# A change to a kernel

A Trainium2 kernel in raw Bass. Each change is traced through the code before it is run; then its result is given, and at the end why.

## The inputs

From the reference program:

~~~python
D_MODEL = 1024
BATCH = 1
SEQ = 512
DEPTH = 2
DEC_BATCH = 1
DEC_SEQ = 32
PAST_LEN = 256
CHUNK = 64
HEAD_DIM = 64
N_HEADS_A = 8
N_HEADS_B = 8
WIDTH_A = N_HEADS_A * HEAD_DIM
WIDTH_B = N_HEADS_B * HEAD_DIM
MIX_WIDTH = WIDTH_A + WIDTH_B
IDX_HEADS = 8
IDX_DIM = 64
TOPK_MAX = 256
Q_BLOCK = 128
N_BUCKETS = 32
T5_MAX_DISTANCE = 128
D_FF = 2816
CONV_WIDTH = 3
EPS = 1e-6
PROJ_SPLITS = (WIDTH_A, WIDTH_A, WIDTH_A, WIDTH_B, WIDTH_B, WIDTH_B, IDX_HEADS * IDX_DIM, IDX_DIM, IDX_HEADS)
PROJ_WIDTH = 3 * WIDTH_A + 3 * WIDTH_B + IDX_HEADS * IDX_DIM + IDX_DIM + IDX_HEADS
kernel_name = "hybrid_stickbreaking_dsa_convffn_step"
_drawn_inputs = setup_inputs
def setup_inputs(seed: int = 0) -> dict:
    key = jax.random.key(seed)
    ks = jax.random.split(key, 20)
    f32 = jnp.float32
    nrm = lambda k, shape, s=1.0: jax.random.normal(k, shape, f32) * s
    return {
        "x_prompt": nrm(ks[0], (BATCH, SEQ, D_MODEL)),
        "x_sample": nrm(ks[1], (DEC_BATCH, DEC_SEQ, D_MODEL)),
        "cache_a_k": nrm(ks[2], (DEPTH, DEC_BATCH, PAST_LEN, N_HEADS_A, HEAD_DIM)),
        "cache_a_v": nrm(ks[3], (DEPTH, DEC_BATCH, PAST_LEN, N_HEADS_A, HEAD_DIM)),
        "cache_b_k": nrm(ks[4], (DEPTH, DEC_BATCH, PAST_LEN, N_HEADS_B, HEAD_DIM)),
        "cache_b_v": nrm(ks[5], (DEPTH, DEC_BATCH, PAST_LEN, N_HEADS_B, HEAD_DIM)),
        "cache_idx_k": nrm(ks[6], (DEPTH, DEC_BATCH, PAST_LEN, IDX_DIM)),
        "state_ffn_conv": nrm(ks[7], (DEPTH, DEC_BATCH, CONV_WIDTH - 1, 2 * D_FF)),
        "rel_bias": nrm(ks[8], (N_BUCKETS, N_HEADS_B), 0.5),
        "norm1": 1.0 + nrm(ks[9], (DEPTH, D_MODEL), 0.01),
        "w_in": nrm(ks[10], (DEPTH, D_MODEL, PROJ_WIDTH), D_MODEL ** -0.5),
        "q_norm": 1.0 + nrm(ks[11], (DEPTH, HEAD_DIM), 0.01),
        "k_norm": 1.0 + nrm(ks[12], (DEPTH, HEAD_DIM), 0.01),
        "w_out": nrm(ks[13], (DEPTH, MIX_WIDTH, D_MODEL), MIX_WIDTH ** -0.5),
        "norm2": 1.0 + nrm(ks[14], (DEPTH, D_MODEL), 0.01),
        "w_up": nrm(ks[15], (DEPTH, D_MODEL, 2 * D_FF), D_MODEL ** -0.5),
        "conv_w": nrm(ks[16], (DEPTH, CONV_WIDTH, 2 * D_FF), CONV_WIDTH ** -0.5),
        "conv_b": nrm(ks[17], (DEPTH, 2 * D_FF), 0.01),
        "w_down": nrm(ks[18], (DEPTH, D_FF, D_MODEL), D_FF ** -0.5),
    }
def setup_inputs(seed=0):
    import zlib
    import numpy as np
    out = dict(_drawn_inputs(seed))
    spreads = {}
    factors = {'q_norm': 8.0, 'k_norm': 6.074, 'norm2': 3.924, 'conv_b': 4.445}
    for name, (base, spread) in spreads.items():
        noise = np.random.default_rng([zlib.crc32(name.encode()), seed]).standard_normal(out[name].shape)
        drawn = base * np.exp(spread * noise) if base else spread * noise
        out[name] = __import__('jax').numpy.asarray(drawn.astype(out[name].dtype))
    for name, factor in factors.items():
        out[name] = (out[name] * factor).astype(out[name].dtype)
    return out
~~~

## The kernel

This version passes the check below. Parts that the changes do not touch are left out, as marked.

~~~python
from contextlib import ExitStack
import math
import numpy as np
import concourse.bass as bass
from concourse import mybir
F32 = mybir.dt.float32
F32R = mybir.dt.float32r
BF16 = mybir.dt.bfloat16
ALU = mybir.AluOpType
ACT = mybir.ActivationFunctionType
P = 128
DM, SEQ, DEPTH, DEC, PAST = 1024, 512, 2, 32, 256
CHUNK, HD, NH, IDX_HEADS = 64, 64, 8, 8
DFF = 2816
EPS = 1e-6
N_BUCKETS, T5_MAX = 32, 128
TOK = SEQ + DEC
HALF = TOK // 2
KT = DM // P
PAIRS = NH // 2
QB = SEQ // P
KS = PAST + DEC
SKB = 3
TOPK_P = min(256, SEQ // 4)
TOPK_S = min(256, (PAST + DEC) // 4)
FT = DFF // P
PARTS = [8, 8, FT - 16]
UFT = 2 * FT
BIG = float(2.0 ** 100)
OUTSIDE = -3.0e38
TAKEN = -3.35e38
TAKEN_MAX = -3.2e38
EARLY = 3
AHEAD = KT - 2
X_CHUNKS = 4
LINE = 640
REL0 = 511
ZCAP = 40.0
COLS = [SEQ - c * P for c in range(QB)]
WOFF = [sum((b + 1) * P for b in range(c)) for c in range(QB + 1)]
def t5_bucket_of(rel):
    half, exact = N_BUCKETS // 2, N_BUCKETS // 4
    base = half if rel > 0 else 0
    n = abs(rel)
    if n < exact:
        return base + n
    large = exact + int(np.float32(np.log(np.float32(n / exact)) / np.float32(math.log(T5_MAX / exact)))
                        * np.float32(half - exact))
    return base + min(large, half - 1)
def constants():
    k, q = np.arange(P)[:, None], np.arange(P)[None, :]
    ident = (k == q)
    f = np.stack([ident, np.ones((P, P)), (k // HD == q // HD), (k + q == P - 1)]).astype(np.float32)
    neg = np.stack([-(k >= q).astype(np.float32), -np.ones((P, P))]).astype(np.float32)
    rep = (k % DEC == q % DEC) & (k < DEC)
    b = np.stack([ident, np.where(k >= q, -BIG, 0.0), rep]).astype(np.float32)
    hot = np.zeros((N_BUCKETS, LINE), np.float32)
    for r in range(LINE):
        hot[t5_bucket_of(r - REL0), r] = 1.0
    return f, neg, b, hot
class Events:
    def __init__(self, sem, keys, by=1):
        self.sem = sem
        self.nth = {k: (i + 1) * by for i, k in enumerate(keys)}
        assert len(self.nth) == len(keys) and keys
        self.per_layer = len(keys) * by
    def at(self, layer, key, this_layer=True):
        return layer * self.per_layer + (self.per_layer * this_layer + self.nth[key])
    def last(self, layer, key):
        return layer * self.per_layer + self.nth[key]
def product(kind, i):
    return [("G", kind, i, 0), ("G", kind, i, 1)]
B_TILES = [(h, b) for h in range(NH) for b in range(QB)] + [("s", 0), ("s", 1)]
# ... lines 74 to 77 left out
    def take():
        half = halves.pop(0)
        if half[3] == 1:
            leave.append(("E", *half[1:3]))
        return [half]
    def left():
        unit = leave.pop(0)
        if unit[1] in ("ak", "bv"):
            turn.append(("T", *unit[1:]))
        return [unit]
    def turned():
        return [turn.pop(0)] if turn else []
# ... lines 90 to 146 left out
def schedule():
# ... lines 148 to 175 left out
        last = part == len(PARTS) - 1
# ... lines 177 to 192 left out
    for st in s:
# ... lines 194 to 202 left out
    return units, out
def ring_before(i, n, slots, total=None):
    if i >= slots:
        return True, i - slots
    return False, max(j for j in range(n) if j % slots == i % slots)
def trunk(nc, io, out):
    units, steps = schedule()
    NU = len(units)
    unit_no = {u: n for n, u in enumerate(units)}
    RAW, SPLIT = 2, 2
# ... lines 213 to 221 left out
    with ctx:
        def sb(name, shape, dt=F32):
            return ctx.enter_context(nc.sbuf_tensor(name, shape, dt))
        def sem(name):
            return ctx.enter_context(nc.semaphore(name))
# ... lines 227 to 229 left out
        with ExitStack() as early:
            def eb(name, shape, dt=F32):
                return early.enter_context(nc.sbuf_tensor(name, shape, dt))
# ... lines 233 to 235 left out
        with ExitStack() as pro:
            x_nat = pro.enter_context(nc.sbuf_tensor("x_nat", [P, QB, DM], F32))
            xs_nat = pro.enter_context(nc.sbuf_tensor("xs_nat", [DEC, DM], F32))
# ... lines 239 to 258 left out
        ident, ones, head_ones, anti = (cf[:, i, :] for i in range(4))
# ... lines 260 to 262 left out
        with ExitStack() as same:
            work = same.enter_context(nc.sbuf_tensor("work", [P, WOFF[QB]], F32))
        sp_lo = sb("sp_lo", [P, WOFF[QB]], F32R)
        wts = sb("wts", [P, WOFF[QB]])
        prob = sb("prob", [P, 2, SEQ])
# ... lines 268 to 270 left out
        sq = sb("sq", [P, 2, TOK])
        nraw = sb("nraw", [P, TOK])
        rows = sb("rows", [P, QB, P])
        rows_s = sb("rows_s", [DEC, P])
        iw_nat = sb("iw_nat", [P, QB + 1, IDX_HEADS])
        gains = sb("gains", [P, 2, KT])
        qk_gain = sb("qk_gain", [P, 2])
        par = sb("par", [P, 6, UFT])
        top8 = sb("top8", [P, QB - 1, 8])
        stat = sb("stat", [P, 4, 4])
        tails = sb("tails", [P, 4, UFT])
        par_nat = cache[0:UFT].rearrange("p a b -> p (a b)")[:, 0:6 * P].rearrange("p (a c) -> p a c", a=6)
        tail_nat = rows[0:UFT]
        one_c = sb("one_c", [P, 1])
        cr_f32 = wts[:, LINE:LINE + 2 * P].rearrange("p (a c) -> p a c", a=2)
        cb_f32 = work[:, LINE:LINE + 3 * P].rearrange("p (a c) -> p a c", a=3)
        U = TOK + 4
        ubuf = {"ua": work[:, 0:U], "ug": work[:, U:2 * U]}
        u_both = work[:, 0:2 * U].rearrange("p (k u) -> p k u", k=2)
        state_in = par[:, 4:6, :].rearrange("p s (k f) -> p f k s", k=2)
        tail_at = [tails[:, 2 * g:2 * g + 2, :].rearrange("p s (k f) -> p f k s", k=2) for g in range(2)]
        cbuf = {"ua": wts[:, 0:U - 2], "ug": wts[:, U:2 * U - 2]}
        g_ps = [ctx.enter_context(nc.psum_tensor(f"g_ps{i}", [P, 2, 512], F32)) for i in range(2)]
        a_pair = [ctx.enter_context(nc.psum_tensor(f"a_ps{i}", [P, 2, 512], F32)) for i in range(2)]
        a_ps = [a_pair[i // 2][:, i % 2, :] for i in range(4)]
        slots = g_ps + a_pair
        def gslot(key):
            return slots[slot_of[key]]
        line_dram = nc.dram_tensor("bias_line", (NH, LINE), F32, kind="Internal").ap()
        def ev(name, keys, by=1):
            return Events(sem(name), keys, by)
        loaded = [ev(f"loaded{i}", [n for n in range(NU) if n % RAW == i], 16) for i in range(RAW)]
        hi_done = ev("hi_done", list(range(NU)))
        lo_done = ev("lo_done", list(range(NU)))
        g_full = ev("g_full", ends)
        g_free = [ev(f"g_free{i}", slot_uses[i]) for i in range(4)]
        par_in = ev("par_in", ["p"], 16 * 5)
        gains_in = ev("gains_in", ["g"], 32)
        cache_in = {k: ev("cache_in_" + k, ["k"], 32 if k == "i" else 16) for k in "abi"}
        vcache_in = {k: ev("vcache_in_" + k, ["v"], 16) for k in "ab"}
        x_keys = [st for st in steps if st[0] == "X"]
        x_split = ev("x_split", x_keys)
        x_new = ev("x_new", [("wo", m) for m in range(KT)] + [("wd", m) for m in range(3 * KT)])
# ... lines 314 to 316 left out
        sqx_done = ev("sqx_done", [("R", 1), ("R", 2)])
        r_full = ev("r_full", [st for st in steps if st[0] == "R"])
        v_done = ev("v_done", norms)
        y_done = ev("y_done", norms)
        r_done = ev("r_done", norms)
        e_done = ev("e_done", [st for st in steps if st[0] == "E"])
# ... lines 323 to 326 left out
        kc_done = ev("kc_done", ["i", "a", "b"])
        IB = QB + 1
        itiles = [(p, e, b) for p in range(PAIRS) for e in range(2) for b in range(1, IB)]
        def score_of(b):
            if b == QB:
                return score[0:DEC, WOFF[QB] - P:]
            return score[:, WOFF[b] - P:WOFF[b + 1] - P]
        i_full = ev("i_full", itiles)
        i_relu = ev("i_relu", itiles)
        i_add = ev("i_add", itiles)
        tk_done = ev("tk_done", ["p", "s"])
        heads = list(range(NH))
        az_full = ev("az_full", heads + ["s"])
        a_min = ev("a_min", [(h, j) for h in heads for j in (1, 2, 0)] + [("s", 0), ("s", 1)])
        a_ln = ev("a_ln", [(h, j) for h in heads for j in (1, 2, 0)] + [("s", 0), ("s", 1)])
        z_keys = [(h, j) for h in heads for j in (1, 2, 0)]
        s_hi = ev("s_hi", z_keys)
        s_lo = ev("s_lo", [(h, j) for h in heads for j in (1, 2)])
        s_lo0 = ev("s_lo0", heads)
        a_sp = ev("a_sp", [(h, j) for h in heads for j in (1, 2, 0)] + [("s", 0), ("s", 1)])
        as_full = ev("as_full", heads + ["s"])
        a_w = ev("a_w", heads + ["s"])
        o_full = ev("o_full", [("a", h) for h in heads] + [("a", "s")] + [("b", h) for h in heads] + [("b", "s")])
        o_out = ev("o_out", [("a", h) for h in heads] + [("a", "s")] + [("b", h) for h in heads] + [("b", "s")])
        btiles = B_TILES
        bl_full = ev("bl_full", btiles)
        b_max = ev("b_max", btiles)
        b_exp = ev("b_exp", btiles)
        b_rcp = ev("b_rcp", btiles)
        b_nrm = ev("b_nrm", btiles)
        bt_full = ev("bt_full", btiles)
        bt_out = ev("bt_out", btiles)
        o_hi = ev("o_hi", list(range(KT)))
        o_split = ev("o_split", list(range(KT)))
        c_tap = ev("c_tap", [(n, f) for f in range(FT) for n in ("ua", "ug")])
        c_done = ev("c_done", [(n, f) for f in range(FT) for n in ("ua", "ug")])
        silu = ev("silu", list(range(FT)))
        a_prod = ev("a_prod", list(range(FT)))
        a_hi = ev("a_hi", list(range(FT)))
        a_lo = ev("a_lo", list(range(FT)))
        tail_nat_done = ev("tail_nat_done", ["t"])
        tail_out = ev("tail_out", ["t"], 64)
        spacer = sem("spacer")
        pro_in = sem("pro_in")
        pro_x = [sem(f"pro_x{i}") for i in range(X_CHUNKS)]
        pro_bias = sem("pro_bias")
        pro_line = sem("pro_line")
        pro_set = sem("pro_set")
        pro_turn = sem("pro_turn")
        pro_turned = sem("pro_turned")
        bias_tiles = [(strip[:, h, :], SEQ) for h in range(NH)] + [(bias_s[:, g, :], KS) for g in range(2)]
# ... lines 378 to 382 left out
        def gview(key, parts=P):
            return gslot(key)[0:parts, :, 0:HALF]
        def halves(ap):
            return ap.rearrange("p (a b) -> p a b", a=2)
        def unit_shape(n):
            kind, i = units[n]
            if kind == "ik":
                return KT, HD + IDX_HEADS
            if kind == "wd":
                return PARTS[i // KT], P
            return KT, P
        def unit_source(l, n):
# ... lines 395 to 405 left out
            else:
                W = NH * HD
# ... lines 408 to 413 left out
        def q_slot(kind, p):
            return q_use.index((kind, p)) % 2
        def k_slot(kind, p):
            return k_use.index((kind, p)) % 2
        def rows_source(kind, p):
            if (kind, p) == ("bv", PAIRS - 1):
                return prob_f(0)
            if kind in ("av", "bv"):
                return (nraw, vb)[p % 2][:]
            return k_t[:, k_slot(kind, p), :]
        def z_view(c):
            bank, off = [(0, 0), (1, 0), (2, 0), (1, COLS[1])][c]
            return a_ps[bank][:, off:off + COLS[c]]
        def w_view(t, c):
            off = [0, 512, 1024, 512 + COLS[1]][c]
            return t[:, off:off + COLS[c]]
        ZB = [(0, 512), (512, 512), (1024, 256)]
        SPLIT_W = [512, COLS[1], 256]
        sp_hi = act_hi[:, PAIRS:KT, :].rearrange("p a b -> p (a b)")
        def prob_f(j):
            return prob[:].rearrange("p a b -> p (a b)")[:, 0:TOK] if j % 2 == 0 else nraw[:]
        sq_keys = list(sq_done.nth)
        def sq_slot(key):
            return sq[:, sq_keys.index(key) % 2, :]
        def turn_ps(i):
            return (a_ps[2], a_ps[3], g_ps[0][:, 0, :], g_ps[1][:, 0, :])[i % 4]
        def x_high(act, which, j):
            act.activation(prob_f(j), x_t[:, j, :], ACT.Copy, scale=gains[:, which - 1, j:j + 1])
            act.drain()
            act.activation(h_hi[:, j, :], prob_f(j), ACT.Copy).then_inc(xg_done.sem, 1)
        def x_low(pool, j):
            pool.tensor_tensor(h_lo[:, j, :], prob_f(j), h_hi[:, j, :].bitcast(F32), ALU.subtract).then_inc(x_split.sem, 1)
        def squares(dve, j):
            part, total = sq[:, 0, :], sq[:, 1, :]
            if j == 0:
                dve.tensor_tensor(total, x_t[:, 0, :], x_t[:, 0, :], ALU.mult)
            else:
                dve.tensor_tensor(part, x_t[:, j, :], x_t[:, j, :], ALU.mult)
                dve.drain()
                dve.tensor_tensor(total, total, part, ALU.add)
            dve.drain()
            if j == KT - 1:
                dve.sem_inc(sqx_done.sem, 1)
        def x_low(pool, j):
            pool.tensor_tensor(h_lo[:, j, :], prob_f(j), h_hi[:, j, :].bitcast(F32), ALU.subtract).then_inc(x_split.sem, 1)
        def freed(eng, key):
            eng.sem_inc(g_free[slot_of[key]].sem, 1)
        row_keys = list(rows_out.nth)
        def prev_rows(eng, l, kind, p):
            i = row_keys.index((kind, p) if kind != "ik" else ("ik",))
            if i:
                eng.wait_ge(rows_out.sem, rows_out.at(l, row_keys[i - 1]))
            else:
                eng.wait_ge(tail_out.sem, tail_out.last(l, "t"))
        def idx_shape(b):
            return (b * P, (b + 1) * P, P) if b < QB else (SEQ, KS, DEC)
        def b_width(t):
            return KS if t[0] == "s" else (t[1] + 1) * P
        o_keys = list(o_full.nth)
        def o_high(j):
            return act_lo[:, (j + KT // 2) % KT, :]
        def f_place(f):
            part = 0
            while f >= PARTS[part]:
                f -= PARTS[part]
                part += 1
            return part, f
        def v_product(pe, l, w, h):
            p = h // 2
            if h == 0:
                pe.wait_ge(t_done.sem, t_done.at(l, ("T", w + "v", PAIRS - 1)))
            key = o_keys[o_keys.index((w, h)) - 1]
            if o_keys.index((w, h)):
                pe.wait_ge(o_out.sem, o_out.at(l, key))
            for c in range(QB):
                mm = pe.matmul(a_ps[3][:, c * P:SEQ], v_nat[:, c, p * P:(p + 1) * P], w_view(wts, c), start=(c == 0), stop=(c == QB - 1), skip_group_check=True)
            mm.then_inc(o_full.sem, 1)
        def user_done(eng, l, kind, p, now=True):
            def w(e, key):
                eng.wait_ge(e.sem, e.at(l, key, now))
# ... lines 494 to 505 left out
        def q_free(eng, l, kind, p):
            same, m = ring_before(q_use.index((kind, p)), len(q_use), 2)
            user_done(eng, l, *q_use[m], now=same)
        def k_free(eng, l, kind, p):
            same, m = ring_before(k_use.index((kind, p)), len(k_use), 2)
            user_done(eng, l, *k_use[m], now=same)
        def topk_rounds(dve, l):
            prompt = [(P, score_of(b), excl[:, WOFF[b]:WOFF[b + 1]]) for b in range(1, QB)]
            sample = [(DEC, score_of(QB), excl_s[:])]
            dve.wait_ge(bl_full.sem, bl_full.last(l, ("s", 1)))
            for b in range(1, QB):
                dve.memset(score_of(b)[0:CHUNK, b * P + CHUNK:(b + 1) * P], OUTSIDE)
# ... lines 518 to 533 left out
        def o_evac(dve, l, w, h):
            dve.wait_ge(o_full.sem, o_full.at(l, (w, h)))
            if (w, h) == ("a", 0):
                dve.wait_ge(g_full.sem, g_full.last(l, ("G", "wd", 3 * KT - 1)))
            t0 = 0 if w == "a" else PAIRS
            if h == "s":
                for e in range(2):
                    r = slice(e * HD, (e + 1) * HD)
                    src = a_ps[3][r, 0:PAIRS * 64].rearrange("p (t e q) -> p t e q", t=PAIRS, e=2)[:, :, e, :]
                    dve.tensor_copy(o_t[r, t0:t0 + PAIRS, SEQ:TOK], src)
            else:
                r = slice((h % 2) * HD, (h % 2 + 1) * HD)
                dve.tensor_copy(o_t[r, t0 + h // 2, 0:SEQ], a_ps[3][r, :])
            dve.drain()
            dve.sem_inc(o_out.sem, 1)
        block = ctx.enter_context(nc.Block())
        @block.sync
        def _(sp):
# ... lines 552 to 574 left out
            with sp.Fori(0, DEPTH) as l:
                for st in steps:
                    k = st[0]
                    if k == "L":
                        n = st[1]
                        same, m = ring_before(n, NU, RAW)
                        sp.wait_ge(lo_done.sem, lo_done.at(l, m, same))
                        sp.sem_inc(spacer, 1)
                        kt, c = unit_shape(n)
                        sp.dma_start(raw[:, n % RAW, 0:kt, 0:c], unit_source(l, n)).then_inc(loaded[n % RAW].sem, 16)
                    elif k == "LG":
                        sp.wait_ge(xg_done.sem, xg_done.at(l, ("X", 1, KT - 1)))
                        sp.sem_inc(spacer, 1)
                        sp.wait_ge(r_done.sem, r_done.last(l, ("bk", PAIRS - 1)))
                        sp.sem_inc(spacer, 1)
                        sp.dma_start(gains[:], io["gains"][l]).then_inc(gains_in.sem, 16)
                        sp.dma_start(qk_gain[:], io["qk_gain"][l]).then_inc(gains_in.sem, 16)
                    elif k == "LK":
                        w = st[1]
                        if w == "i":
                            sp.wait_ge(g_full.sem, g_full.last(l, ("par",)))
                            sp.sem_inc(spacer, 1)
                            src = io["cache_idx_k"][l][0].rearrange("(t p) d -> p t d", p=P)
# ... lines 598 to 851 left out
        def _(pe):
# ... lines 853 to 857 left out
            for j in range(KT):
# ... lines 859 to 863 left out
                for t in range(QB):
                    pe.transpose(g[:, 0, t * P:(t + 1) * P], x_nat[:, t, j * P:(j + 1) * P], ident)
                pe.transpose(g[:, 1, 0:DEC], xs_nat[:, j * P:(j + 1) * P], ident[0:DEC, 0:DEC]).then_inc(pro_full, 1)
            pe.wait_ge(pro_free, KT)
            pe.wait_ge(pro_line, 16 * (2 * NH + 1))
            for i, (b, w) in enumerate(bias_tiles):
                if i >= 4:
                    pe.wait_ge(pro_turned, i - 3)
                pe.matmul(turn_ps(i)[:, 0:w], anti, b, start=True, stop=True).then_inc(pro_turn, 1)
            pe.wait_ge(pro_turned, len(bias_tiles))
            for s in (i_full, az_full, as_full, o_full, bl_full, bt_full, r_full):
                pe.sem_inc(s.sem, s.per_layer)
            with pe.Fori(0, DEPTH) as l:
                for st in steps:
                    k = st[0]
                    if st[:3] in use_no:
                        g = gslot(st[:3])
                        if not (k == "G" and st[3] == 1):
# ... lines 882 to 884 left out
                            if slot == 2 and turn == 0:
                                pe.wait_ge(v_done.sem, v_done.at(l, ("R", 2)))
                            elif slot == 3 and turn == 0:
                                pe.wait_ge(o_out.sem, o_out.at(l, ("b", "s")))
                                pe.wait_ge(bt_out.sem, bt_out.at(l, ("s", 1)))
                            else:
                                pe.wait_ge(g_free[slot].sem, g_free[slot].at(l, mine[turn - 1], turn > 0))
                    if k == "G":
                        n = unit_no[(st[1], st[2])]
# ... lines 894 to 896 left out
                        if st[3] == 0:
                            pe.wait_ge(lo_done.sem, lo_done.at(l, n))
                        for j in range(st[3] * kt // 2, (st[3] + 1) * kt // 2):
                            xh, xl = h_hi[:, j, :], h_lo[:, j, :]
# ... lines 901 to 904 left out
                            if kind == "wd":
                                xh, xl = act_hi[:, j, :], act_lo[:, j, :]
                                if i % KT == 0:
                                    pe.wait_ge(a_lo.sem, a_lo.at(l, sum(PARTS[:i // KT]) + j))
                            if kind == "wo":
                                xh, xl = o_high(j), act_hi[:, j, :]
                                if i < 2:
                                    pe.wait_ge(o_split.sem, o_split.at(l, j))
                            for a in range(2):
                                mov = slice(a * HALF, (a + 1) * HALF)
# ... lines 915 to 938 left out
                    elif k == "R":
                        if st[1] == 1:
                            pe.wait_ge(g_free[2].sem, g_free[2].last(l, slot_uses[2][-1]))
                            pe.wait_ge(sqx_done.sem, sqx_done.at(l, st))
                        else:
                            pe.wait_ge(b_exp.sem, b_exp.at(l, btiles[-1]))
                            pe.wait_ge(sqx_done.sem, sqx_done.at(l, st))
                        for a in range(2):
                            mm = pe.matmul(a_ps[a][:, 0:HALF], ones, sq[:, 1, a * HALF:(a + 1) * HALF], start=True, stop=True)
# ... lines 948 to 954 left out
                    elif k == "T":
                        kind, p = st[1], st[2]
                        if kind == "bk":
                            pe.wait_ge(r_done.sem, r_done.at(l, ("bk", p)))
                            pe.sem_inc(spacer, 1)
                        else:
                            pe.wait_ge(e_done.sem, e_done.at(l, ("E", kind, p)))
                            pe.sem_inc(spacer, 1)
                        c = HD + IDX_HEADS if kind == "ik" else P
                        src = rows_source(kind, p)[0:c]
                        for t in range(QB):
                            pe.transpose(g[:, 0, t * P:t * P + c], src[:, t * P:(t + 1) * P], ident[0:c, 0:c])
                        pe.transpose(g[0:DEC, 1, 0:c], src[:, SEQ:TOK], ident[0:c, 0:c]).then_inc(g_full.sem, 1)
                    elif k == "tail":
                        pe.wait_ge(a_hi.sem, a_hi.at(l, FT - 1))
# ... lines 970 to 973 left out
                    elif k == "IDX":
                        p = st[1]
                        pe.wait_ge(e_done.sem, e_done.at(l, ("E", "iq", p)))
                        if p == 0:
                            pe.wait_ge(ikdup.sem, l * ikdup.per_layer + 2 * ikdup.per_layer)
                            pe.wait_ge(kc_done.sem, kc_done.at(l, "i"))
                            pe.wait_ge(o_out.sem, o_out.last(l, ("b", "s")))
                            pe.wait_ge(v_done.sem, v_done.at(l, ("R", 1)))
                            pe.wait_ge(g_free[3].sem, g_free[3].last(l, slot_uses[3][-1]))
                        for e in range(2):
                            for b in range(1, IB):
# ... lines 985 to 989 left out
                                keys = ik_t[:, 0:w] if b < QB else iks_t[:, 0:w]
                                pe.matmul(a_ps[i % 4][0:nq, 0:w], q_pad[:, q_slot("iq", p), e, q0:q0 + nq], keys, start=True, stop=True).then_inc(i_full.sem, 1)
                    elif k == "AZ":
                        h = st[1]
                        p, e = divmod(h, 2)
                        pe.wait_ge(e_done.sem, e_done.at(l, ("E", "ak", p)))
                        if h == 0:
                            pe.wait_ge(i_relu.sem, i_relu.at(l, itiles[-1]))
# ... lines 998 to 1005 left out
                    elif k == "AS":
                        h = st[1]
                        pe.wait_ge(a_sp.sem, a_sp.at(l, (h, 1)))
                        last = w_view(work, QB - 1)
                        pe.matmul(z_view(3), neg_tri, last, start=False, stop=False, skip_group_check=True)
                        for c in (2, 1, 0):
                            if c == 2:
                                pe.wait_ge(s_lo.sem, s_lo.at(l, (h, 2)))
                            if c == 0:
                                pe.wait_ge(s_lo0.sem, s_lo0.at(l, h))
                            z = z_view(c)
                            pe.matmul(z[:, (3 - c) * P:], neg_ones, last, start=False, stop=False, skip_group_check=True)
# ... lines 1018 to 1026 left out
                    elif k in ("ASZ", "ASS", "ASV"):
                        zs = [a_ps[0][:, 0:256], a_ps[0][:, 256:512], a_ps[1][0:DEC, 0:256]]
                        if k == "ASZ":
                            pe.wait_ge(a_w.sem, a_w.at(l, NH - 1))
                            pe.wait_ge(kc_done.sem, kc_done.at(l, "a"))
                            pe.wait_ge(vcache_in["a"].sem, vcache_in["a"].at(l, "v"))
                            for kb in range(SKB):
# ... lines 1034 to 1040 left out
                        elif k == "ASS":
                            pe.wait_ge(a_sp.sem, a_sp.at(l, ("s", 1)))
                            sps = [work[:, 0:256], work[:, 256:512], work[0:DEC, 512:768]]
                            pe.matmul(zs[0], neg_tri, sps[0], start=False, stop=False, skip_group_check=True)
# ... lines 1045 to 1047 left out
                            pe.matmul(zs[1], neg_ones[0:DEC, :], sps[2], start=False, stop=True, skip_group_check=True)
                            pe.matmul(zs[2], neg_tri[0:DEC, 0:DEC], sps[2], start=False, stop=True, skip_group_check=True).then_inc(as_full.sem, 1)
                        else:
                            pe.wait_ge(a_w.sem, a_w.at(l, "s"))
                            pe.wait_ge(o_out.sem, o_out.at(l, ("a", NH - 1)))
                            for p in range(PAIRS):
                                for kb in range(SKB):
# ... lines 1055 to 1058 left out
                    elif k == "BL" and st[1] < len(btiles):
# ... lines 1060 to 1065 left out
                            pe.wait_ge(a_w.sem, a_w.at(l, "s"))
                        if i >= 2:
                            pe.wait_ge(b_exp.sem, b_exp.at(l, btiles[i - 2]))
                        if t == (0, 1):
                            pe.wait_ge(tk_done.sem, tk_done.at(l, "p"))
                        if h == "s":
                            if b == 0:
                                pe.wait_ge(kc_done.sem, kc_done.at(l, "b"))
                                pe.wait_ge(tk_done.sem, tk_done.at(l, "s"))
                            for r in range(2):
                                p = 2 * b + r
                                pe.matmul(z[r * 64:(r + 1) * 64, :], q_smp[:, p, :, :], ks_t["b"][:, p, :], start=True, stop=False, skip_group_check=True)
                            pe.matmul(z, rep_b[0:DEC, :], excl_s[:], start=False, stop=True, skip_group_check=True).then_inc(bl_full.sem, 1)
                        else:
                            p, e = divmod(h, 2)
                            if b == 0 and e == 0:
                                pe.wait_ge(r_done.sem, r_done.at(l, ("bk", p)))
                            pe.matmul(z, q_pad[:, q_slot("bq", p), e, b * P:(b + 1) * P], k_t[:, k_slot("bk", p), 0:w], start=True, stop=False)
                            pe.matmul(z, ident_b, excl[:, WOFF[b]:WOFF[b] + w], start=False, stop=True).then_inc(bl_full.sem, 1)
                    elif k == "BT":
                        i = st[1]
                        pe.wait_ge(b_nrm.sem, b_nrm.at(l, btiles[i]))
                        if i:
                            pe.wait_ge(bt_out.sem, bt_out.at(l, btiles[i - 1]))
                        w = b_width(btiles[i])
                        for c in range((w + P - 1) // P):
                            n = min(P, w - c * P)
                            mm = pe.transpose(a_ps[2][0:n, c * P:(c + 1) * P], prob[:, i % 2, c * P:c * P + n], ident)
                        mm.then_inc(bt_full.sem, 1)
                    elif k == "BV":
                        if st[1] != "s":
                            pe.wait_ge(bt_out.sem, bt_out.at(l, (st[1], QB - 1)))
                            v_product(pe, l, "b", st[1])
                        else:
                            pe.wait_ge(bt_out.sem, bt_out.at(l, ("s", 1)))
                            pe.wait_ge(vcache_in["b"].sem, vcache_in["b"].at(l, "v"))
                            pe.wait_ge(o_out.sem, o_out.at(l, ("b", NH - 1)))
                            for p in range(PAIRS):
                                for kb in range(SKB):
                                    r = P if kb < 2 else DEC
                                    o = (p // 2) * 384 + kb * P + (p % 2) * 64
                                    mm = pe.matmul(a_ps[3][:, p * 64:(p + 1) * 64], vs_nat["b"][0:r, kb, p * P:(p + 1) * P], wts[0:r, o:o + 64],
                                                   start=(kb == 0), stop=(kb == SKB - 1))
                            mm.then_inc(o_full.sem, 1)
            for i in range(QB + 1):
                if i == 0:
                    pe.wait_ge(x_new.sem, (DEPTH + 1) * x_new.per_layer)
                    pe.wait_ge(tail_nat_done.sem, (DEPTH + 1) * tail_nat_done.per_layer)
                if i >= 2:
# ... lines 1115 to 1120 left out
        def _(dve):
# ... lines 1122 to 1125 left out
            dve.memset(q_smp[:], 0.0)
            dve.memset(one_c[:], 1.0)
            dve.memset(excl[:, 0:P], 0.0)
            dve.drain()
            dve.memset(excl[0:CHUNK, CHUNK:P], -BIG)
            dve.drain()
            dve.sem_inc(pro_set, 1)
            for j in range(KT):
                dve.wait_ge(pro_full, j + 2)
                g = g_ps[(j + 1) % 2]
                dve.tensor_copy(x_t[:, j, 0:SEQ], g[:, 0, :])
                dve.tensor_copy(x_t[:, j, SEQ:TOK], g[:, 1, 0:DEC])
                dve.drain()
                dve.sem_inc(pro_free, 1)
                if j < EARLY:
                    squares(dve, j)
            dve.sem_inc(x_new.sem, x_new.per_layer)
            for i, (b, w) in enumerate(bias_tiles):
                dve.wait_ge(pro_turn, i + 1)
                dve.tensor_copy(b, turn_ps(i)[:, 0:w]).then_inc(pro_turned, 1)
            dve.drain()
            for s in g_free + [v_done, r_done, e_done, kc_done, i_add, tk_done, a_min, a_sp, s_lo0, o_out, b_max, b_rcp, o_split, sqx_done, c_done, a_prod, a_lo]:
                dve.sem_inc(s.sem, s.per_layer)
            for j in range(EARLY, AHEAD):
                squares(dve, j)
            with dve.Fori(0, DEPTH) as l:
                topk = topk_rounds(dve, l)
                for st in steps:
                    k = st[0]
                    if k == "par":
                        dve.wait_ge(g_full.sem, g_full.at(l, st))
                        dve.wait_ge(gains_in.sem, gains_in.at(l, "g"))
                        dve.tensor_copy(par[:].rearrange("p a f -> p (a f)"), gslot(st)[:, 0, 0:6 * UFT])
                        dve.tensor_scalar(qk_gain[:, 0:1], qk_gain[:, 0:1], HD ** -0.5, None, ALU.mult)
                        dve.drain()
                        freed(dve, st)
                    elif k == "kc":
                        dve.wait_ge(g_full.sem, g_full.at(l, st))
                        dve.wait_ge(o_full.sem, o_full.last(l, (st[1], "s")))
                        g = gslot(st)
                        for a in range(2):
                            dve.tensor_copy(ks_t[st[1]][:, 2 * a:2 * a + 2, 0:PAST], g[:, a, :].rearrange("p (b k) -> p b k", b=2))
                        dve.drain()
                        dve.sem_inc(kc_done.sem, 1)
                        freed(dve, st)
                    elif k == "kci":
                        dve.wait_ge(g_full.sem, g_full.at(l, st))
                        dve.wait_ge(i_full.sem, i_full.last(l, itiles[-1]))
                        dve.tensor_copy(iks_t[:, 0:PAST], gslot(st)[:, 0, 0:PAST])
                        dve.drain()
# ... lines 1176 to 1229 left out
                    elif k == "E":
# ... lines 1231 to 1233 left out
                        if kind in ("iq", "aq"):
# ... lines 1235 to 1238 left out
                            if kind == "aq":
                                dve.drain()
                                if p == 0:
                                    dve.wait_ge(o_full.sem, o_full.last(l, ("b", "s")))
                                for e in range(2):
                                    r = slice(e * HD, (e + 1) * HD)
                                    dve.tensor_copy(q_smp[r, p, e, :], q_pad[r, q_slot(kind, p), e, SEQ:TOK])
                        elif kind in ("ik", "av", "bv", "ak"):
# ... lines 1247 to 1258 left out
                            if kind == "ik":
                                dve.wait_ge(i_full.sem, i_full.last(l, itiles[-1]))
                                dve.tensor_copy(ik_t[0:HD, :], dst[0:HD, :])
                                dve.tensor_copy(iks_t[0:HD, PAST:KS], dst[0:HD, SEQ:TOK])
# ... lines 1263 to 1273 left out
                        else:
                            col = p if kind == "ua" else FT + p
                            u = ubuf[kind]
                            if p == 0:
                                dve.wait_ge(r_done.sem, r_done.at(l, ("R", 2)))
                                dve.wait_ge(bt_out.sem, bt_out.at(l, ("s", 1)))
                                dve.memset(u[:, 0:2], 0.0)
# ... lines 1281 to 1309 left out
                    elif k == "IDX":
                        for e in range(2):
                            for b in range(1, IB):
# ... lines 1313 to 1317 left out
                                if h == 0 and b == 1:
                                    dve.wait_ge(t_done.sem, t_done.at(l, ("T", "ik", 0)))
                                    dve.wait_ge(g_full.sem, g_full.last(l, ("G", "wd", 3 * KT - 1)))
                                dst = score_of(b)
                                if h == 0:
# ... lines 1323 to 1331 left out
                    elif k == "AZ":
# ... lines 1333 to 1336 left out
                        else:
                            dve.wait_ge(c_done.sem, c_done.last(l, ("ug", FT - 1)))
                        for j in (1, 2, 0):
                            o, w = ZB[j]
                            dve.tensor_scalar(work[:, o:o + w], a_ps[j][:, 0:w], ZCAP, None, ALU.min).then_inc(a_min.sem, 1)
                    elif k == "AP":
                        h = st[1]
                        for j in (1, 2, 0):
                            o, w = ZB[j]
                            dve.wait_ge(a_ln.sem, a_ln.at(l, (h, j)))
                            dve.tensor_tensor(work[:, o:o + w], work[:, o:o + w], a_ps[j][:, 0:w], ALU.max).then_inc(a_sp.sem, 1)
                        dve.wait_ge(s_hi.sem, s_hi.at(l, (h, 0)))
                        dve.tensor_tensor(sp_lo[:, 0:SPLIT_W[0]], work[:, 0:SPLIT_W[0]], sp_hi[:, 0:SPLIT_W[0]].bitcast(F32), ALU.subtract).then_inc(s_lo0.sem, 1)
                    elif k == "ASZ":
                        dve.wait_ge(az_full.sem, az_full.at(l, "s"))
                        dve.wait_ge(as_full.sem, as_full.at(l, NH - 1))
                        views = ((P, 0, 512, a_ps[0]), (DEC, 512, 256, a_ps[1]))
                        for j, (r, o, w, z) in enumerate(views):
                            dve.tensor_scalar(work[0:r, o:o + w], z[0:r, 0:w], ZCAP, None, ALU.min).then_inc(a_min.sem, 1)
                    elif k == "ASP":
                        views = ((P, 0, 512, a_ps[0]), (DEC, 512, 256, a_ps[1]))
                        for j, (r, o, w, z) in enumerate(views):
                            dve.wait_ge(a_ln.sem, a_ln.at(l, ("s", j)))
                            dve.tensor_tensor(work[0:r, o:o + w], work[0:r, o:o + w], z[0:r, 0:w], ALU.max).then_inc(a_sp.sem, 1)
                    elif k == "ASV":
                        o_evac(dve, l, "a", "s")
                    elif k == "AW":
                        o_evac(dve, l, "a", st[1])
                    elif k == "BL":
                        i = st[1]
                        if i < len(btiles):
                            t = btiles[i]
                            w = b_width(t)
                            dve.wait_ge(bl_full.sem, bl_full.at(l, t))
                            if i >= 4:
                                dve.wait_ge(b_nrm.sem, b_nrm.at(l, btiles[i - 4]))
                                dve.sem_inc(spacer, 1)
                            else:
                                dve.wait_ge(b_nrm.sem, b_nrm.last(l, btiles[i - 4]))
                                dve.sem_inc(spacer, 1)
                            bias = bias_s[:, t[1], :] if t[0] == "s" else strip[:, t[0], SEQ - w:SEQ]
                            dve.tensor_tensor_reduce(a_ps[i % 2][:, 0:w], a_ps[i % 2][:, 0:w], bias, 1.0, TAKEN, ALU.add, ALU.max, stat[:, i % 4, 0:1])
                            dve.drain()
                            dve.tensor_scalar(stat[:, i % 4, 1:2], stat[:, i % 4, 0:1], -1.0, None, ALU.mult).then_inc(b_max.sem, 1)
                        if i:
                            dve.wait_ge(b_exp.sem, b_exp.at(l, btiles[i - 1]))
                            s = (i - 1) % 4
                            dve.reciprocal(stat[:, s, 3:4], stat[:, s, 2:3]).then_inc(b_rcp.sem, 1)
                    elif k == "BV":
                        o_evac(dve, l, "b", st[1])
                    elif k == "O":
                        j = st[1]
                        dve.wait_ge(o_hi.sem, o_hi.at(l, j))
                        dve.tensor_tensor(act_hi[:, j, :], o_t[:, j, :], o_high(j).bitcast(F32), ALU.subtract).then_inc(o_split.sem, 1)
            for i in range(QB + 1):
                r = P if i < QB else DEC
                dve.wait_ge(y_full, i + 1)
                dst = x_nat[:, i, :] if i < QB else xs_nat[:]
                dve.tensor_copy(dst.rearrange("p (a c) -> p a c", a=2), g_ps[i % 2][0:r, :, :]).then_inc(y_nat, 1)
        @block.gpsimd
        def _(pool):
            for s in (lo_done, s_lo, b_nrm):
                pool.sem_inc(s.sem, s.per_layer)
            pool.sem_inc(x_split.sem, x_split.per_layer - AHEAD)
            for j in range(AHEAD):
                pool.wait_ge(xg_done.sem, xg_done.at(-1, ("X", 1, j)))
                x_low(pool, j)
            with pool.Fori(0, DEPTH) as l:
                for st in steps:
                    k = st[0]
                    if k == "C":
                        n = st[1]
                        kt, c = unit_shape(n)
                        pool.wait_ge(hi_done.sem, hi_done.at(l, n))
                        s = n % SPLIT
                        pool.tensor_tensor(w_lo[:, s, 0:kt, 0:c], raw[:, n % RAW, 0:kt, 0:c], w_hi[:, s, 0:kt, 0:c].bitcast(F32), ALU.subtract).then_inc(lo_done.sem, 1)
                    elif k == "X":
                        pool.wait_ge(xg_done.sem, xg_done.at(l, st))
                        x_low(pool, st[2])
                    elif k == "AP":
                        h = st[1]
                        for j in (1, 2):
                            o, w = ZB[j][0], SPLIT_W[j]
                            pool.wait_ge(s_hi.sem, s_hi.at(l, (h, j)))
                            pool.tensor_tensor(sp_lo[:, o:o + w], work[:, o:o + w], sp_hi[:, o:o + w].bitcast(F32), ALU.subtract).then_inc(s_lo.sem, 1)
                    elif k == "BL" and st[1]:
                        i = st[1] - 1
                        w = b_width(btiles[i])
                        pool.wait_ge(b_rcp.sem, b_rcp.at(l, btiles[i]))
                        pool.sem_inc(spacer, 1)
                        pool.tensor_scalar(prob[:, i % 2, 0:w], prob[:, i % 2, 0:w], stat[:, i % 4, 3:4], 1.0, ALU.mult, ALU.mult).then_inc(b_nrm.sem, 1)
_OUT = [("y_p", (1, SEQ, DM)), ("y_s", (1, DEC, DM)),
        ("p_ak", (DEPTH, 1, SEQ, NH, HD)), ("p_av", (DEPTH, 1, SEQ, NH, HD)),
        ("p_bk", (DEPTH, 1, SEQ, NH, HD)), ("p_bv", (DEPTH, 1, SEQ, NH, HD)),
        ("p_ik", (DEPTH, 1, SEQ, HD)), ("p_conv", (DEPTH, 1, 2, 2 * DFF)),
        ("s_ak", (DEPTH, 1, DEC, NH, HD)), ("s_av", (DEPTH, 1, DEC, NH, HD)),
        ("s_bk", (DEPTH, 1, DEC, NH, HD)), ("s_bv", (DEPTH, 1, DEC, NH, HD)),
        ("s_ik", (DEPTH, 1, DEC, HD)), ("s_conv", (DEPTH, 1, 2, 2 * DFF))]
def kernel(**inputs):
    import concourse.bacc as bacc
    from concourse.bass_utils import run_bass_kernel_spmd
    nc = bacc.Bacc("TRN2", target_bir_lowering=False, num_devices=1)
    data = {k: np.ascontiguousarray(v) for k, v in inputs.items()}
    norm1, norm2 = (data.pop(n).reshape(DEPTH, KT, P).transpose(0, 2, 1) for n in ("norm1", "norm2"))
    data["gain_0"] = np.ascontiguousarray(norm1[0])
    data["gains"] = np.ascontiguousarray(np.stack([np.roll(norm1, -1, axis=0), norm2], 2))
    qk = np.stack([data.pop("q_norm"), data.pop("k_norm")], 2)
    data["qk_gain"] = np.ascontiguousarray(np.concatenate([qk, qk], 1))
    data["c_f32"], data["c_neg"], data["c_mask"], data["hot"] = constants()
    io = {}
    arrays = {}
    for name, a in data.items():
        arrays["in_" + name] = a
        io[name] = nc.dram_tensor("in_" + name, a.shape, mybir.dt.from_np(a.dtype), kind="ExternalInput").ap()
    out = {}
    for name, shape in _OUT:
        ap = nc.dram_tensor("out_" + name, shape, F32, kind="ExternalOutput").ap()
# ... lines 1454 to 1464 left out
~~~

## The check

Each version is built for the chip and then run in the instruction-level simulator with its race detector on. The run must end, and the outputs must be finite and agree with the reference within bounds. A version can fail by a data race, a semaphore race, a deadlock, NaN or inf, wrong values, a read of memory that it has not written, or a refusal by the build. The simulator fills memory that was never written with NaN and refuses most reads of bytes that still belong to an earlier tile. The race detector takes semaphore waits and drains, with what follows from them, as order. Queue order serves between TensorE's matmuls and transposes, except in the row-tile case below; on another engine it does not order a compute instruction's write after an earlier compute instruction's read, whatever the distance. It also counts as data races, when nothing orders them, two engines on one PSUM bank and 32-partition quadrant, reads included; two matmuls from different row tiles of one tiling mode into one bank and quadrant; and two Pool instructions in which different Q7 cores both read or both write the same 16 partitions, the cores being counted from each operand's start partition. A wait on an engine's compute instruction covers its earlier compute instructions. Most reads of SBUF or PSUM bytes last written under another tensor's name are refused, padding included.

## Change 1, to the kernel above

~~~diff
--- before.py
+++ after.py
@@ -289,6 +289,7 @@
         u_both = work[:, 0:2 * U].rearrange("p (k u) -> p k u", k=2)
         state_in = par[:, 4:6, :].rearrange("p s (k f) -> p f k s", k=2)
         tail_at = [tails[:, 2 * g:2 * g + 2, :].rearrange("p s (k f) -> p f k s", k=2) for g in range(2)]
+        diag = work[:, 0:2 * P].rearrange("p (a c) -> p a c", a=2)
         cbuf = {"ua": wts[:, 0:U - 2], "ug": wts[:, U:2 * U - 2]}
         g_ps = [ctx.enter_context(nc.psum_tensor(f"g_ps{i}", [P, 2, 512], F32)) for i in range(2)]
         a_pair = [ctx.enter_context(nc.psum_tensor(f"a_ps{i}", [P, 2, 512], F32)) for i in range(2)]
@@ -352,8 +353,7 @@
         bl_full = ev("bl_full", btiles)
         b_max = ev("b_max", btiles)
         b_exp = ev("b_exp", btiles)
-        b_rcp = ev("b_rcp", btiles)
-        b_nrm = ev("b_nrm", btiles)
+        b_diag = ev("b_diag", btiles)
         bt_full = ev("bt_full", btiles)
         bt_out = ev("bt_out", btiles)
         o_hi = ev("o_hi", list(range(KT)))
@@ -1084,13 +1084,13 @@
                             pe.matmul(z, ident_b, excl[:, WOFF[b]:WOFF[b] + w], start=False, stop=True).then_inc(bl_full.sem, 1)
                     elif k == "BT":
                         i = st[1]
-                        pe.wait_ge(b_nrm.sem, b_nrm.at(l, btiles[i]))
+                        pe.wait_ge(b_diag.sem, b_diag.at(l, btiles[i]))
                         if i:
                             pe.wait_ge(bt_out.sem, bt_out.at(l, btiles[i - 1]))
                         w = b_width(btiles[i])
                         for c in range((w + P - 1) // P):
                             n = min(P, w - c * P)
-                            mm = pe.transpose(a_ps[2][0:n, c * P:(c + 1) * P], prob[:, i % 2, c * P:c * P + n], ident)
+                            mm = pe.matmul(a_ps[2][0:n, c * P:(c + 1) * P], prob[:, i % 2, c * P:c * P + n], diag[:, i % 2, :], start=True, stop=True)
                         mm.then_inc(bt_full.sem, 1)
                     elif k == "BV":
                         if st[1] != "s":
@@ -1144,7 +1144,7 @@
                 dve.wait_ge(pro_turn, i + 1)
                 dve.tensor_copy(b, turn_ps(i)[:, 0:w]).then_inc(pro_turned, 1)
             dve.drain()
-            for s in g_free + [v_done, r_done, e_done, kc_done, i_add, tk_done, a_min, a_sp, s_lo0, o_out, b_max, b_rcp, o_split, sqx_done, c_done, a_prod, a_lo]:
+            for s in g_free + [v_done, r_done, e_done, kc_done, i_add, tk_done, a_min, a_sp, s_lo0, o_out, b_max, o_split, sqx_done, c_done, a_prod, a_lo]:
                 dve.sem_inc(s.sem, s.per_layer)
             for j in range(EARLY, AHEAD):
                 squares(dve, j)
@@ -1368,12 +1368,6 @@
                             t = btiles[i]
                             w = b_width(t)
                             dve.wait_ge(bl_full.sem, bl_full.at(l, t))
-                            if i >= 4:
-                                dve.wait_ge(b_nrm.sem, b_nrm.at(l, btiles[i - 4]))
-                                dve.sem_inc(spacer, 1)
-                            else:
-                                dve.wait_ge(b_nrm.sem, b_nrm.last(l, btiles[i - 4]))
-                                dve.sem_inc(spacer, 1)
                             bias = bias_s[:, t[1], :] if t[0] == "s" else strip[:, t[0], SEQ - w:SEQ]
                             dve.tensor_tensor_reduce(a_ps[i % 2][:, 0:w], a_ps[i % 2][:, 0:w], bias, 1.0, TAKEN, ALU.add, ALU.max, stat[:, i % 4, 0:1])
                             dve.drain()
@@ -1381,7 +1375,9 @@
                         if i:
                             dve.wait_ge(b_exp.sem, b_exp.at(l, btiles[i - 1]))
                             s = (i - 1) % 4
-                            dve.reciprocal(stat[:, s, 3:4], stat[:, s, 2:3]).then_inc(b_rcp.sem, 1)
+                            dve.reciprocal(stat[:, s, 3:4], stat[:, s, 2:3])
+                            dve.drain()
+                            dve.tensor_scalar(diag[:, (i - 1) % 2, :], ident, stat[:, s, 3:4], None, ALU.mult).then_inc(b_diag.sem, 1)
                     elif k == "BV":
                         o_evac(dve, l, "b", st[1])
                     elif k == "O":
@@ -1395,7 +1391,7 @@
                 dve.tensor_copy(dst.rearrange("p (a c) -> p a c", a=2), g_ps[i % 2][0:r, :, :]).then_inc(y_nat, 1)
         @block.gpsimd
         def _(pool):
-            for s in (lo_done, s_lo, b_nrm):
+            for s in (lo_done, s_lo):
                 pool.sem_inc(s.sem, s.per_layer)
             pool.sem_inc(x_split.sem, x_split.per_layer - AHEAD)
             for j in range(AHEAD):
@@ -1419,12 +1415,6 @@
                             o, w = ZB[j][0], SPLIT_W[j]
                             pool.wait_ge(s_hi.sem, s_hi.at(l, (h, j)))
                             pool.tensor_tensor(sp_lo[:, o:o + w], work[:, o:o + w], sp_hi[:, o:o + w].bitcast(F32), ALU.subtract).then_inc(s_lo.sem, 1)
-                    elif k == "BL" and st[1]:
-                        i = st[1] - 1
-                        w = b_width(btiles[i])
-                        pool.wait_ge(b_rcp.sem, b_rcp.at(l, btiles[i]))
-                        pool.sem_inc(spacer, 1)
-                        pool.tensor_scalar(prob[:, i % 2, 0:w], prob[:, i % 2, 0:w], stat[:, i % 4, 3:4], 1.0, ALU.mult, ALU.mult).then_inc(b_nrm.sem, 1)
 _OUT = [("y_p", (1, SEQ, DM)), ("y_s", (1, DEC, DM)),
         ("p_ak", (DEPTH, 1, SEQ, NH, HD)), ("p_av", (DEPTH, 1, SEQ, NH, HD)),
         ("p_bk", (DEPTH, 1, SEQ, NH, HD)), ("p_bv", (DEPTH, 1, SEQ, NH, HD)),
~~~

### Trace

1. The hunks in order, facts only.
 - `diag = work[:, 0:2 * P]` is a new view, two [128,128] fp32 slots on columns 0 to 255 of `work`.
 - `b_rcp` and `b_nrm` are dropped; `b_diag = ev("b_diag", btiles)` is created.
 - PE `BT` waits `b_diag` instead of `b_nrm`, and `transpose(..., ident)` becomes `matmul(..., diag[:, i % 2, :], start=True, stop=True)` into `a_ps[2]`.
 - DVE's prologue list loses `b_rcp`.
 - DVE `BL` loses its two `b_nrm` waits with their spacers.
 - DVE `BL` gains a drain after `reciprocal`, and a `tensor_scalar` writing `diag[:, (i - 1) % 2, :]` that increments `b_diag`.
 - Pool's prologue list loses `b_nrm`.
 - Pool's `BL` branch, which scaled `prob` in place, is gone.

2. The `diag` view. Shape: 2 * P = 256 columns, split as a = 2 and c = 128, so it fits in `work` of WOFF[4] = 128 + 256 + 384 + 512 = 1280 columns. Is it written before it is read, under one name? `tensor_scalar(diag[:, (i - 1) % 2, :], ident, ...)` fills all 128 partitions and 128 columns, and PE reads it through the same tensor, `work`. The view takes no extra space.

3. Do older users of `work` columns 0 to 255 collide with the first `diag` write? In layer 0 the last a-phase users are `ASP` on DVE, ACT's ln, and the `ASS` matmuls with `sps[0] = work[:, 0:256]`. PE's `BL` section has `pe.wait_ge(a_w.sem, a_w.at(l, "s"))`, and DVE waits `bl_full` for tile 0, which a later PE instruction posts. A wait on an engine's compute instruction covers its earlier compute instructions, so the `ASS` reads are complete. The condition guarding that `a_w` wait is left out, as are the lines of a_phase. Later, the `ua` and `ug` evacuation waits `bt_out.at(l, ("s", 1))` before `ubuf` is written, which follows the last BT product.

4. The product. For tile (0, 0), w = 128, c = 0, n = 128: stationary `prob[:, 0, 0:128]`, moving `diag[:, 0, :]`, output `a_ps[2][0:128, 0:128]`. The result is prob.T @ diag, whose entry [k, q] is prob[q, k] / sum[q]. That equals transpose after normalisation. For the sample tile w = 288, the third chunk has n = 32 and writes 32 partitions at columns 256 to 383. Both operands are fp32 in SBUF, the output is in one 2 KiB bank, and each chunk writes with `start=True` on its own columns with nothing accumulating, so clearing bits harms nothing.

5. The new semaphore's arithmetic. `Events.at` returns `layer * self.per_layer + (self.per_layer * this_layer + self.nth[key])`. With `this_layer=True` and layer 0 the target is per_layer + nth. Hence each event waited on by `at` needs a head start of one full per_layer before the loop. How many is that? B_TILES has 8 * 4 + 2 = 34 keys and `by` is 1, so per_layer is 34, and `b_diag.at(0, (0, 0))` is 0 + 34 + 1 = 35.

6. Who gives the head start? Before the change, Pool ran `for s in (lo_done, s_lo, b_nrm): pool.sem_inc(s.sem, s.per_layer)`, and DVE's list held `b_rcp`. After it, Pool's list is `(lo_done, s_lo)` and DVE's list runs `..., o_out, b_max, o_split, ...` without `b_diag`. PE's list is `(i_full, az_full, as_full, o_full, bl_full, bt_full, r_full)`. Could an omitted ACT or SP prologue supply it? The diff introduces the name `b_diag` in exactly three places: its creation, the PE wait and the DVE increment. An unchanged line cannot name it. Could a generic step in `ev` do it? `ev` only returns `Events(sem(name), keys, by)`, and the constructor issues no increment. So `b_diag` starts at 0.

7. Values through layer 0. DVE at `BL` i = 1 posts 1, at i = 2 posts 2, at a middle trip i = 17 would post 17, and at i = 34 (the step without a tile) would post 34. PE's first `BT` has i = 0 and waits for 35. Even if every DVE step of the layer ran, the semaphore would stop at 34, one below the target.

8. Can layer 1 supply the missing increment? DVE would first have to leave layer 0. Its later steps need PE: `o_evac(dve, l, "b", st[1])` waits `o_full`, which `v_product` posts in PE program order after `BT`, and `BV` on PE itself waits `bt_out` of tile (0, 3), which follows `bt_full`. PE is in one instruction stream and is held at the `BT` wait, so `bt_full` for tile 0 is never posted, no `BV` is reached, and DVE stops at or before its first `BV`. The order of steps is left out (schedule), yet with PE held on any schedule the 35th increment lies behind `o_full`. The cycle closes.

9. Remaining places. The removed DVE wait on `b_nrm` of tile i - 4 guarded `stat[:, i % 4, ...]` against Pool's read; Pool no longer reads `stat`, and DVE's own read of column 3 at `BL` i - 3 is followed by the drain after `tensor_tensor_reduce` at a later trip before that column is rewritten. The `reciprocal` to `tensor_scalar` dependency has the added `dve.drain()`. Slot reuse of `diag` at i = 3 against the PE read of tile 0 rests on ACT's wait before reusing `prob`, in lines left out; layer 0 halts on tile 0 anyway.

10. Weighing. The layout and the algebra hold on the printed lines. The missing prologue increment of 34 is certain on every schedule and is met at the first `BT` of layer 0, where PE waits for 35 on a semaphore that can reach 34 at most. A possible reuse race on `diag` is unproven and would come later. The forecast is a hang.

Verdict before the run: it deadlocks (chance of passing: 3 in 100).

### Result

The version deadlocked.

~~~text
DeadlockException: Deadlock detected!
simulate(): machine quiescent with 13 timeline(s) still parked — deadlock:
  Core 0: PE waits for DVE, DVE waits for PE.
  The program has branches, so an instruction said to be still to come may never run.
  Core 0: PE is stuck at I-6047 (Matmult, kernel.py:1093): b_diag (Sem149) is 2 and must be >= 35. DVE I-12033 (TensorScalarPtr, kernel.py:1380) adds 1 on each pass of its loop, and DVE is stuck in that loop at I-12067; 33 more instructions would add to it.
  Core 0: DVE is stuck at I-12067 (CustomDveAnt, kernel.py:1372): bl_full (Sem146) is 37 and must be >= 38. PE I-5965 (Matmult, kernel.py:1084) adds 1 on each pass of its loop, and PE is stuck in that loop at I-6047; 33 more instructions would add to it.
  Core 0: ACT is stuck at I-2248 (Activation, kernel.py:799): bt_full (Sem150) is 34 and must be >= 35. PE I-6047 (Matmult, kernel.py:1093) would add 1, but PE is stuck at it; 33 more instructions would add to it.
  Core 0
~~~

## Trying a fix

Steps 5 to 7 found it. PE's `BT` matmul needs `b_diag` at 35, while DVE has posted only 2, having had no start of 34. DVE (`bl_full` 37 of 38) and ACT (`bt_full` 34 of 35) park behind PE. DVE's prologue list must name `b_diag`.

~~~diff
--- before.py
+++ after.py
@@ -1145,5 +1145,5 @@
                 dve.tensor_copy(b, turn_ps(i)[:, 0:w]).then_inc(pro_turned, 1)
             dve.drain()
-            for s in g_free + [v_done, r_done, e_done, kc_done, i_add, tk_done, a_min, a_sp, s_lo0, o_out, b_max, o_split, sqx_done, c_done, a_prod, a_lo]:
+            for s in g_free + [v_done, r_done, e_done, kc_done, i_add, tk_done, a_min, a_sp, s_lo0, o_out, b_max, b_diag, o_split, sqx_done, c_done, a_prod, a_lo]:
                 dve.sem_inc(s.sem, s.per_layer)
             for j in range(EARLY, AHEAD):
~~~

With 34 posted before the loop, tile 0's `diag` write brings `b_diag` to 35, and PE proceeds in both layers. The hidden risk is `diag` slot reuse: DVE waits `b_exp` of tile i - 1, and ACT likely writes that `prob` slot only after `bt_full` of tile i - 3, which also ends PE's read of `diag`. Left-out users of `work` are a smaller risk. A pass is more likely than not. Chance of passing: 88 in 100.

The patched version passed the check.

The pass confirms that the start of 34 in DVE's list cures the fault, and the change is kept whole. "DVE's prologue list must name `b_diag`" is too strong: by the count, another engine's list could supply the 34, which was not tried. The forecast's reading of ACT's `prob` wait guessed at left-out lines; the pass shows no race on `diag`. The patched version was not run on a chip.

## Why change 1 failed

The deciding rule is the code's own counting: a wait whose target comes from `at` counts one `per_layer` that has to be added before the loop, by an engine that names the event. Before the change Pool's list did this for `b_nrm` and DVE's list for `b_rcp`.

A chip would hang too: the Trainium skill's "Debugging Trainium Hangs" page names unsatisfiable semaphore waits as a cause of kernel hangs.

The trace in hindsight. The trace's forecast was right. Step 6 decided it, by finding `b_diag` named only at its creation, the PE wait and the DVE increment. Steps 5 and 7 gave the target, which the message confirms, and the ceiling of 34 for one layer. The schedule that places the `BL` steps is left out, but the message bears the count out: one instruction named and 33 more add to `b_diag` on each pass.

Step 8 left open where DVE stops; the result places it at `BL` 3, before any `BV`. Step 3 (the condition around the `a_w` wait, a_phase) and step 9 (ACT's wait before `prob` is reused) rested on left-out lines. The patched version keeps the same `diag` columns and slots and passes, so the simulator found no race there.

To carry over. When a change replaces a semaphore whose wait targets include a head start of one layer, check that some engine adds that start to the new semaphore before the loop, in a list or on a line of its own, or that the targets no longer count it. Compare the first target with all the increments that can arrive while that wait holds.
